# A change to a kernel

A Trainium2 kernel in Tile for eight cores. Each change is traced through the code before it is run; then its result is given, and at the end why.

## The inputs

From the reference program:

~~~python
D_MODEL = 1024
BATCH = 1
SEQ = 512
DEPTH = 2
CHUNK = 64
N_MIXERS = 2
N_A_LAYERS = (DEPTH + 1) // 2
N_B_LAYERS = DEPTH // 2
SGU_CHUNK = 2 * CHUNK
SGU_HALF = D_MODEL
SGU_GROUPS = 16
SGU_GROUP_DIM = SGU_HALF // SGU_GROUPS
RWKV_HEAD_DIM = 64
RWKV_HEADS = D_MODEL // RWKV_HEAD_DIM
DECAY_LORA = 64
AAA_LORA = 64
GATE_LORA = 160
GN_EPS = 64e-5
N_SHIFT_MIX = 6
FFN_DIM = 2816
CONV_WIDTH = 3
RMS_EPS = 1e-6
kernel_name = "hybrid_sgu_rwkv7_convffn_trunk"
_drawn_inputs = setup_float32
def setup_float32(seed: int = 0) -> dict:
    key = jax.random.key(0)
    ks = iter(jax.random.split(key, 40))
    f32 = jnp.float32
    def nrm(shape, scale):
        return jax.random.normal(next(ks), shape, f32) * scale
    def gain(shape):
        return 1.0 + 0.05 * jax.random.normal(next(ks), shape, f32)
    D, NA, NB = D_MODEL, N_A_LAYERS, N_B_LAYERS
    H2, F2 = 2 * SGU_HALF, 2 * FFN_DIM
    return {
        "x": nrm((BATCH, SEQ, D), 1.0),
        "norm_mix_g": gain((DEPTH, D)),
        "norm_ffn_g": gain((DEPTH, D)),
        "norm_final_g": gain((D,)),
        "sgu_w_in": nrm((NA, D, H2), D ** -0.5),
        "sgu_b_in": nrm((NA, H2), 0.02),
        "sgu_g_v": gain((NA, SGU_HALF)),
        "sgu_w_s": nrm((NA, SGU_GROUPS, SGU_CHUNK, SGU_CHUNK), 0.5 * SGU_CHUNK ** -0.5),
        "sgu_b_s": gain((NA, SGU_GROUPS, SGU_CHUNK)),
        "sgu_w_out": nrm((NA, SGU_HALF, D), SGU_HALF ** -0.5),
        "rwkv_mu": jax.random.uniform(next(ks), (NB, N_SHIFT_MIX, D), f32),
        "rwkv_w_r": nrm((NB, D, D), D ** -0.5),
        "rwkv_w_k": nrm((NB, D, D), D ** -0.5),
        "rwkv_w_v": nrm((NB, D, D), D ** -0.5),
        "rwkv_w_o": nrm((NB, D, D), D ** -0.5),
        "rwkv_w0": jax.random.uniform(next(ks), (NB, D), f32, minval=-6.0, maxval=-1.0),
        "rwkv_w1": nrm((NB, D, DECAY_LORA), 0.1 * D ** -0.5),
        "rwkv_w2": nrm((NB, DECAY_LORA, D), 0.1 * DECAY_LORA ** -0.5),
        "rwkv_a0": nrm((NB, D), 0.1),
        "rwkv_a1": nrm((NB, D, AAA_LORA), 0.1 * D ** -0.5),
        "rwkv_a2": nrm((NB, AAA_LORA, D), 0.1 * AAA_LORA ** -0.5),
        "rwkv_g1": nrm((NB, D, GATE_LORA), D ** -0.5),
        "rwkv_g2": nrm((NB, GATE_LORA, D), GATE_LORA ** -0.5),
        "rwkv_k_k": 0.85 + 0.05 * jax.random.normal(next(ks), (NB, D), f32),
        "rwkv_k_a": gain((NB, D)),
        "rwkv_r_k": nrm((NB, RWKV_HEADS, RWKV_HEAD_DIM), 0.1),
        "rwkv_ln_w": gain((NB, D)),
        "rwkv_ln_b": nrm((NB, D), 0.02),
        "ffn_w_up": nrm((DEPTH, D, F2), D ** -0.5),
        "ffn_conv_w": nrm((DEPTH, CONV_WIDTH, F2), CONV_WIDTH ** -0.5),
        "ffn_conv_b": nrm((DEPTH, F2), 0.02),
        "ffn_w_down": nrm((DEPTH, FFN_DIM, D), FFN_DIM ** -0.5),
    }
def setup_float32(seed=0):
    import zlib
    import numpy as np
    out = dict(_drawn_inputs(seed))
    spreads = {}
    factors = {'sgu_b_in': 3.023,
     'sgu_g_v': 4.26,
     'rwkv_w1': 8.0,
     'rwkv_w2': 8.0,
     'rwkv_a0': 3.486,
     'rwkv_a1': 8.0,
     'rwkv_a2': 8.0,
     'rwkv_ln_w': 2.834,
     'rwkv_ln_b': 8.0,
     'ffn_conv_b': 2.958}
    for name, (base, spread) in spreads.items():
        noise = np.random.default_rng([zlib.crc32(name.encode()), seed]).standard_normal(out[name].shape)
        drawn = base * np.exp(spread * noise) if base else spread * noise
        out[name] = __import__('jax').numpy.asarray(drawn.astype(out[name].dtype))
    for name, factor in factors.items():
        out[name] = (out[name] * factor).astype(out[name].dtype)
    return out
def setup_inputs():
    return {k: jnp.asarray(v).astype(jnp.bfloat16) for k, v in setup_float32(0).items()}
~~~

## The kernel

This version passes the check below. Parts that the changes do not touch are left out, as marked.

~~~python
import numpy as np
import ml_dtypes
from concourse import mybir
import concourse.bass as bass
BF = mybir.dt.bfloat16
F32 = mybir.dt.float32
AF = mybir.ActivationFunctionType
ALU = mybir.AluOpType
C8 = ("core_a", "core_b", "hbm")
G8 = [list(range(8))]
def input_shard_spec():
    return {
        "x": (None, C8, None),
        "sgu_w_s": (None, C8, None, None),
        "sgu_b_s": (None, C8, None),
        "sgu_g_v": (None, C8),
        "rwkv_w_r": (None, None, C8),
        "rwkv_w_k": (None, None, C8),
        "rwkv_w_v": (None, None, C8),
        "rwkv_w0": (None, C8),
        "rwkv_w2": (None, None, C8),
        "rwkv_a0": (None, C8),
        "rwkv_a2": (None, None, C8),
        "rwkv_g2": (None, None, C8),
        "rwkv_k_k": (None, C8),
        "rwkv_k_a": (None, C8),
        "rwkv_r_k": (None, C8, None),
        "rwkv_ln_w": (None, C8),
        "rwkv_ln_b": (None, C8),
        "ffn_w_down": (None, C8, None),
    }
PAD = 16
NT = 512
def _consts():
    cols = {}
    parts = []
    pos = 0
    def add(name, a):
        nonlocal pos
        full = np.zeros((128, a.shape[1]), np.float32)
        full[: a.shape[0]] = a
        cols[name] = (pos, a.shape[1])
        parts.append(full)
        pos += a.shape[1]
    i128 = np.eye(128)
    add("id", i128)
    add("ones", np.ones((128, 128)))
    blk = np.zeros((128, 128))
    blk[:64, :64] = 1
    blk[64:, 64:] = 1
    add("blk", blk)
    s = np.arange(128)[:, None]
    t = np.arange(128)[None, :]
    add("causal", (s <= t).astype(np.float32))
    s64 = np.arange(64)[:, None]
    t64 = np.arange(64)[None, :]
    two = np.eye(2)
    strict = np.kron(two, (s64 < t64).astype(np.float32))
    incl = np.concatenate([(s64 <= t64)] * 2, 0).astype(np.float32)
    add("m192", np.concatenate([strict, incl], 1))
    for b in (1, 2, 4, 8, 16, 32):
        add(
            f"lv{b}",
            np.kron(two, ((s64 // (2 * b) == t64 // (2 * b)) & ((s64 // b) % 2 == 0) & ((t64 // b) % 2 == 1)).astype(np.float32)),
        )
    add("lvT1", np.kron(two, ((s64 // 2 == t64 // 2) & (s64 % 2 == 1) & (t64 % 2 == 0)).astype(np.float32)))
    add("cen", np.eye(128) - blk / 64.0)
    sel = np.zeros((2, 128))
    sel[0, :64] = 1
    sel[1, 64:] = 1
    add("sel", sel)
    return np.concatenate(parts, 1).astype(ml_dtypes.bfloat16), cols
def kernel(tc, ins, outs):
    from contextlib import ExitStack
    with ExitStack() as ctx:
        _kernel(ctx, tc, ins, outs)
def _kernel(ctx, tc, ins, outs):
    nc = tc.nc
    out = outs[0]
    P = 128
    cst_np, cc = _consts()
    cst_d = nc.inline_tensor(cst_np, name="cst")
    wp = ctx.enter_context(tc.tile_pool(name="wp", bufs=1))
    sp = ctx.enter_context(tc.tile_pool(name="sp", bufs=1))
    ps = ctx.enter_context(tc.tile_pool(name="ps", bufs=8, space=bass.MemoryType.PSUM))
    def bank(name):
        return ps.tile([P, 512], F32, name=name, tag="ps")
    V, S, T, GP = nc.vector, nc.scalar, nc.tensor, nc.gpsimd
    def bcm(ap, n):
# ... lines 90 to 119 stand in the diff
        (16, ins["norm_final_g"].rearrange("(k p) -> k p", p=128)),
        (24, ins["rwkv_mu"][0].rearrange("m (k p) -> (m k) p", p=128)),
        (72, ins["rwkv_w0"][0:1, :]),
        (73, ins["rwkv_a0"][0:1, :]),
        (74, ins["rwkv_k_k"][0:1, :]),
        (75, ins["rwkv_k_a"][0:1, :]),
        (76, ins["rwkv_r_k"][0].rearrange("h n -> (h n)").unsqueeze(0)),
# ... lines 127 to 270 stand in the diff
        for k in range(8):
            T.matmul(o, ga[:, k, PAD + b * 128 : PAD + b * 128 + 128], win[:, k, 128:256], start=(k == 0), stop=False)
        T.matmul(o, ones1[:], bv[:], start=False, stop=True)
    vt = sp.tile([P, 4, 128], BF, name="vt")
    S.activation(vt[:].rearrange("p b c -> p (b c)"), pvt[:], AF.Gelu)
    vsq = sp.tile([P, 4, 128], F32, name="vsq")
    V.tensor_tensor(out=vsq[:], in0=vt[:], in1=vt[:], op=ALU.mult)
# ... lines 278 to 289 stand in the diff
    vrs = sp.tile([P, 4], F32, name="vrs")
    lnexp(vrs[:], vs[:], dict(bias=eps_r[:], scale=1.0 / 1024), dict(scale=-0.5), vln[:])
    vn = sp.tile([P, 4, 128], BF, name="vn")
    V.tensor_tensor(out=vn[:], in0=vt[:], in1=bci(vrs[:], 128), op=ALU.mult)
    pm = bank("pm")
# ... lines 295 to 305 stand in the diff
        out=ym[:], in0=pm[:].rearrange("p (b t) -> p b t", b=4), scalar=VA[:, 17:18], in1=bcm(bsb[:], 4), op0=ALU.mult, op1=ALU.add
# ... lines 307 to 414 stand in the diff
        p = bank(nm)
        for k in range(8):
            T.matmul(p[:], W1[i][:, k, :], ga[:, k, PAD:], start=(k == 0), stop=False)
        for k in range(8):
            T.matmul(p[:], W2[i][:, k, :], ga[:, k, PAD - 1 : PAD - 1 + NT], start=False, stop=(k == 7))
        return p
    TAGS = dict(yu="lw", bn="Lm", yln="kmx", yrs="kln", yc="tw", y="kk0", ysq="ksq", yg="hw")
    def st(name, dt=F32, shape=None):
        tag = TAGS.get(name, name)
        return rp.tile(shape or [P, 512], dt, name=name, tag=tag)
    bdz = {}
    for nm in ("AR", "BB", "KB", "VBc"):
        w_ = 192 if nm == "AR" else 128
        t_ = rp.tile([P, 8, w_], BF, name=nm)
        GP.memset(t_[:, :, 0:128], 0.0)
        bdz[nm] = t_
    AR, BB, KB, VBc = bdz["AR"], bdz["BB"], bdz["KB"], bdz["VBc"]
    rst = st("rst", BF)
    GP.memset(rst[:], 1.0)
    GP.memset(rst[:].rearrange("p (c t) -> p c t", c=8)[:, :, 0:1], 0.0)
    sv = st("sv", F32, [P, 6])
    V.tensor_scalar(out=sv[:, 0:2], in0=VT[:, 72:74], scalar1=0.5, scalar2=None, op0=ALU.mult)
    V.tensor_scalar(out=sv[:, 2:3], in0=VT[:, 74:75], scalar1=-1.0, scalar2=None, op0=ALU.mult)
    V.tensor_scalar(out=sv[:, 3:4], in0=VT[:, 75:76], scalar1=0.5, scalar2=None, op0=ALU.mult)
    V.tensor_scalar(out=sv[:, 4:5], in0=VT[:, 75:76], scalar1=-0.5, scalar2=1.0, op0=ALU.mult, op1=ALU.add)
    def c8(t):
        return t[:].rearrange("p (c t) -> p c t", c=8)
    def bd_mul(dst, x, y, engs):
        for h, e in enumerate(engs):
            o = slice(64 * h, 64 * h + 64)
            e.tensor_tensor(out=dst[o, :, o], in0=c8(x)[o], in1=c8(y)[o], op=ALU.mult)
    pk = mix_mm(1, "pk")
    kk0 = st("kk0", BF)
    V.tensor_scalar(out=kk0[:], in0=pk[:], scalar1=sv[:, 2:3], scalar2=None, op0=ALU.mult)
    ksq = st("ksq", BF)
    S.activation(ksq[:], kk0[:], AF.Square)
    pss = bank("pss")
    T.matmul(pss[:], CS("blk"), ksq[:], start=True, stop=True)
    hw = st("hw", BF)
    V.tensor_tensor(out=hw[:], in0=la[:, 0, PAD:], in1=la[:, 1, PAD - 1 : PAD - 1 + NT], op=ALU.add)
    S.activation(hw[0:64], hw[0:64], AF.Tanh)
    pwl = bank("pwl")
    T.matmul(pwl[:], wa2[0:64, :], hw[0:64, :], start=True, stop=True)
    pal = bank("pal")
    T.matmul(pal[:], wa2[64:128, :], hw[64:128, :], start=True, stop=True)
    tw = st("tw")
    S.activation(tw[:], pwl[:], AF.Tanh, bias=sv[:, 0:1], scale=0.5)
    ta = st("ta")
    S.activation(ta[:], pal[:], AF.Tanh, bias=sv[:, 1:2], scale=0.5)
    hg1 = st("hg1", BF)
    GP.tensor_tensor(out=hg1[:], in0=la[:, 2, PAD:], in1=la[:, 3, PAD - 1 : PAD - 1 + NT], op=ALU.add)
    hg2 = st("hg2", BF, [32, 512])
    GP.tensor_tensor(out=hg2[:], in0=la[:32, 4, PAD:], in1=la[:32, 5, PAD - 1 : PAD - 1 + NT], op=ALU.add)
    S.activation(hg1[:], hg1[:], AF.Tanh, scale=0.5)
    S.activation(hg2[:], hg2[:], AF.Tanh, scale=0.5)
    lw = st("lw")
    ce = -0.5 * float(np.exp(-0.5))
    V.tensor_scalar(out=lw[:], in0=tw[:], scalar1=ce, scalar2=ce, op0=ALU.mult, op1=ALU.add)
    L = st("L")
    V.tensor_tensor_scan(out=L[:], data0=rst[:], data1=lw[:], initial=0.0, op0=ALU.mult, op1=ALU.add)
    Lm = st("Lm")
    V.tensor_tensor(out=Lm[:], in0=L[:], in1=lw[:], op=ALU.subtract)
    an = st("an", BF)
    V.tensor_scalar(out=an[:], in0=ta[:], scalar1=-0.5, scalar2=-0.5, op0=ALU.mult, op1=ALU.add)
    kf = st("kf", BF)
    V.tensor_scalar(out=kf[:], in0=ta[:], scalar1=sv[:, 3:4], scalar2=sv[:, 4:5], op0=ALU.mult, op1=ALU.add)
    kmx = st("kmx")
    V.tensor_scalar(out=kmx[:], in0=pss[:], scalar1=1e-24, scalar2=None, op0=ALU.max)
# ... lines 483 to 494 left out
    V.tensor_tensor(out=kk[:], in0=kk0[:], in1=krs[:], op=ALU.mult)
    bb = st("bb", BF)
    V.tensor_tensor(out=bb[:], in0=kk[:], in1=an[:], op=ALU.mult)
# ... lines 498 to 500 left out
    V.tensor_tensor(out=AR[:, :, 128:192], in0=c8(pr_), in1=c8(e1), op=ALU.mult)
    kp = st("kp", BF)
    V.tensor_tensor(out=kp[:], in0=pk[:], in1=kf[:], op=ALU.mult)
    bd_mul(KB, kp, e3, (V, GP))
    GP.tensor_scalar(out=hg1[:], in0=hg1[:], scalar1=0.5, scalar2=0.5, op0=ALU.mult, op1=ALU.add)
    GP.tensor_scalar(out=hg2[:], in0=hg2[:], scalar1=0.5, scalar2=0.5, op0=ALU.mult, op1=ALU.add)
    rk = st("rk", BF)
    V.scalar_tensor_tensor(out=rk[:], in0=pr_[:], scalar=VT[:, 76:77], in1=kp[:], op0=ALU.mult, op1=ALU.mult)
# ... lines 509 to 529 left out
    V.tensor_tensor(out=Y[:], in0=MB[:, :, 0:128], in1=bcm(CS("lv1"), 8), op=ALU.mult)
    V.tensor_tensor(out=Y[:], in0=Y[:], in1=bcm(ID, 8), op=ALU.add)
    for hf in range(2):
# ... lines 533 to 535 left out
        V.tensor_tensor(out=sl4(X, hf), in0=v2(pma), in1=bcm(CS("lvT1"), 4), op=ALU.mult)
        V.tensor_tensor(out=sl4(X, hf), in0=sl4(X, hf), in1=bcm(ID, 4), op=ALU.add)
# ... lines 538 to 551 left out
        for hf in range(2):
# ... lines 553 to 557 left out
        for hf in range(2):
# ... lines 559 to 589 left out
    for q in range(4):
# ... lines 591 to 593 left out
        (S.copy if q % 2 else V.tensor_copy)(WU[:, 2 * q : 2 * q + 2].rearrange("p c v -> p (c v)"), pwu[:])
# ... lines 595 to 597 left out
    for hf in range(2):
        pgt = bank("pgt")
        phh = bank("phh")
        for c in range(4):
            c_ = hf * 4 + c
            f = slice(c * 128, c * 128 + 128)
            T.matmul(pgt[:, f], WU[:, c_, 0:128], BT[:, c_, :], start=True, stop=True)
        for c in range(4):
            c_ = hf * 4 + c
            f = slice(c * 128, c * 128 + 128)
            T.matmul(phh[:, f], BT[:, c_, :], WU[:, c_, 128:256], start=True, stop=False)
            T.matmul(phh[:, f], KT[:, c_, :], VB[:, c_, :], start=False, stop=True)
        V.tensor_tensor(out=sl4(GB, hf), in0=v2(pgt), in1=bcm(ID, 4), op=ALU.add)
        V.tensor_tensor(out=sl4(HB, hf), in0=v2(phh), in1=bci(PCt[:, 4 * hf : 4 * hf + 4], 128), op=ALU.mult)
    V.tensor_copy(SB[:, 1, :], HB[:, 0, :])
    for c in range(1, 7):
        pch = bank("pch")
        T.matmul(pch[:, :128], GB[:, c, :], SB[:, c, :], start=True, stop=True)
        V.scalar_tensor_tensor(
            out=SB[:, c + 1, :], in0=pch[:, :128], scalar=PCt[:, c : c + 1], in1=HB[:, c, :], op0=ALU.mult, op1=ALU.add
        )
    pre = bank("pre")
    pyu = bank("pyu")
    for c in range(8):
        f = slice(c * 64, c * 64 + 64)
        T.matmul(pre[:, f], WU[:, c, 0:128], MB[:, c, 128:192], start=True, stop=True)
    for c in range(8):
        f = slice(c * 64, c * 64 + 64)
# ... lines 626 to 628 left out
    V.tensor_tensor(out=RE[:], in0=pre[:].rearrange("p (c t) -> p c t", c=8), in1=AR[:, :, 128:192], op=ALU.add)
    yu = st("yu")
    S.copy(yu[:], pyu[:])
    pbn = bank("pbn")
    T.matmul(pbn[:], CS("blk"), rk[:], start=True, stop=True)
    bn = st("bn")
    V.tensor_tensor(out=bn[:], in0=pbn[:], in1=vT[:], op=ALU.mult)
    GP.tensor_scalar(out=bn[:], in0=bn[:], scalar1=VT[:, 78:79], scalar2=None, op0=ALU.add)
    pg = bank("pg")
    T.matmul(pg[:], g2a[:], hg1[:], start=True, stop=False)
    T.matmul(pg[:], g2b[:], hg2[:], start=False, stop=True)
    py_ = bank("py_")
    for c in range(1, 8):
        T.matmul(py_[:, c * 64 : c * 64 + 64], SB[:, c, :], RE[:, c, :], start=True, stop=True)
    y = st("y", BF)
    V.tensor_copy(y[:, 0:64], yu[:, 0:64])
    V.tensor_tensor(out=y[:, 64:], in0=py_[:, 64:], in1=yu[:, 64:], op=ALU.add)
    pcn = bank("pcn")
    T.matmul(pcn[:], CS("cen"), y[:], start=True, stop=True)
    ysq = st("ysq", BF)
    S.activation(ysq[:], pcn[:], AF.Square)
    pvr = bank("pvr")
    T.matmul(pvr[:], CS("blk"), ysq[:], start=True, stop=True)
    yln = st("yln")
    yrs = st("yrs")
    lnexp(yrs[:], pvr[:], dict(bias=eps_g[:], scale=1.0 / 64), dict(scale=-0.5), yln[:])
    yc = st("yc")
    V.scalar_tensor_tensor(out=yc[:], in0=pcn[:], scalar=VT[:, 77:78], in1=yrs[:], op0=ALU.mult, op1=ALU.mult)
# ... lines 657 to 674 stand in the diff
~~~

## The check

Each version is built for the chip and then run in the instruction-level simulator with its race detector on. The run must end, and the outputs must be finite and agree with the reference within bounds. A version can fail by a data race, a semaphore race, a deadlock, NaN or inf, wrong values, a read of memory that it has not written, or a refusal by the build. The simulator fills memory that was never written with NaN and refuses most reads of bytes that still belong to an earlier tile. Tile gives a tile its slot at its first write; tiles of one tag take their slots in the order in which the code first writes them, while other ready work may be reordered; a deadlock over slots is found when the kernel is built.

## Change 1, to the kernel above

~~~diff
--- before.py
+++ after.py
@@ -90,30 +90,129 @@
         return ap.unsqueeze(1).to_broadcast([ap.shape[0], n, ap.shape[1]])
     def bci(ap, n):
         return ap.unsqueeze(2).to_broadcast([ap.shape[0], ap.shape[1], n])
+    E = mybir.EngineType
+    MAN = {E.PE, E.Activation, E.DVE, E.Pool, E.SP}
+    ctx.enter_context(tc.manual_schedule(engines=MAN))
+    def gate(frm, to):
+        tc.add_manual_dep(
+            frm.ins, to.ins.name, mybir.DependencyInfo(mybir.DependencyClass.Sync, mybir.DependencyReason.DATA), reason="gate"
+        )
     SY = nc.sync
     xo = wp.tile([64, 1024], BF, name="xo")
     SY.dma_start(out=xo[:], in_=ins["x"][0])
     cst = wp.tile([P, cst_np.shape[1]], BF, name="cst_sb")
-    nc.scalar.dma_start(out=cst[:, 0:256], in_=cst_d[:, 0:256])
+    S.dma_start(out=cst[:, 0:256], in_=cst_d[:, 0:256])
     def CS(n):
         a, w = cc[n]
         return cst[:, a : a + w]
-    VRa = wp.tile([18, 128], BF, name="VRa")
-    nc.scalar.dma_start(out=VRa[0:16, :], in_=ins["norm_mix_g"].rearrange("l (k p) -> (l k) p", p=128))
+    VRa = wp.tile([16, 128], BF, name="VRa")
+    S.dma_start(out=VRa[:], in_=ins["norm_mix_g"].rearrange("l (k p) -> (l k) p", p=128))
     pid = SY.partition_id()
     win = wp.tile([P, 8, 256], BF, name="win")
     wsrc = ins["sgu_w_in"][0].rearrange("(k p) f -> p k f", p=128)
     SY.dma_start(out=win[:, :, 128:256], in_=wsrc[:, :, bass.ds(pid * 128 + 1024, 128)])
-    SY.dma_start(out=VRa[16:17, :], in_=ins["sgu_b_in"][0:1, bass.ds(pid * 128, 128)])
+    VRb = wp.tile([2, 128], BF, name="VRb")
+    bs = wp.tile([2, 128], BF, name="bs")
     bv = wp.tile([1, 128], BF, name="bv")
-    SY.dma_start(out=bv[:], in_=ins["sgu_b_in"][0:1, bass.ds(pid * 128 + 1024, 128)])
-    SY.dma_start(out=win[:, :, 0:128], in_=wsrc[:, :, bass.ds(pid * 128, 128)])
     wsr = wp.tile([P, 2, 128], BF, name="wsr")
-    nc.scalar.dma_start(out=wsr[:], in_=ins["sgu_w_s"][0].rearrange("g t s -> t g s"))
-    nc.scalar.dma_start(out=cst[:, 256:], in_=cst_d[:, 256:])
-    bs = wp.tile([2, 128], BF, name="bs")
-    nc.gpsimd.dma_start(out=VRa[17:18, :], in_=ins["sgu_g_v"][0:1, :])
-    nc.gpsimd.dma_start(out=bs[:], in_=ins["sgu_b_s"][0])
+    def load_sq(t, src):
+        src = src.rearrange("(k p) f -> p k f", p=128)
+        for k in range(8):
+            for q in range(2):
+                SY.dma_start(out=t[:, k, q * 512 : q * 512 + 512], in_=src[:, k, q * 512 : q * 512 + 512])
+    wup, wdn = [], []
+    def load_up(l):
+        t = wp.tile([P, 8, 2, 352], BF, name=f"wup{l}")
+        src = ins["ffn_w_up"][l].rearrange("(k p) (q f) -> p k q f", p=128, q=2)
+        for k in range(8):
+            SY.dma_start(out=t[:, k], in_=src[:, k, :, bass.ds(pid * 352, 352)])
+        wup.append(t)
+    def load_dn(l):
+        d = wp.tile([P, 3, 1024], BF, name=f"wdn{l}")
+        dsrc = ins["ffn_w_down"][l]
+        for i in range(3):
+            n = 128 if i < 2 else 96
+            for q in range(2):
+                SY.dma_start(out=d[:n, i, q * 512 : q * 512 + 512], in_=dsrc[i * 128 : i * 128 + n, q * 512 : q * 512 + 512])
+        wdn.append(d)
+    eps_r = wp.tile([P, 1], F32, name="eps_r")
+    V.memset(eps_r[:], 1e-6)
+    eps_g = wp.tile([P, 1], F32, name="eps_g")
+    V.memset(eps_g[:], 64e-5)
+    kkb = wp.tile([P, 1], F32, name="kkb")
+    V.memset(kkb[:], 0.5 * 20 * float(np.log(2.0)))
+    ones1 = wp.tile([1, 128], BF, name="ones1")
+    V.memset(ones1[:], 1.0)
+    CR = wp.tile([8, 2, 384], BF, name="CR")
+    GP.memset(CR[:], 0.0)
+    preload = lambda: S.preload_act_table_set("natural_log_exp_and_others")
+    preload()
+    hT = sp.tile([P, 8, 64], F32, name="hT")
+    def lnexp(dst, src, ln_kw, exp_kw, tmp):
+        S.activation(tmp, src, AF.Ln, **ln_kw)
+        S.activation(dst, tmp, AF.Exp, **exp_kw)
+    def gathered(name, n=8):
+        t = sp.tile([P, n, PAD + NT], BF, name=name, tag=f"hnA{n}", bufs=1)
+        V.memset(t[:, :, 0:PAD], 0.0)
+        return t
+    class Normed:
+        def __init__(self, nm, gt):
+            self.gt = gt
+            self.ga = gathered(nm)
+            self.hg = sp.tile([P, 8, 64], BF, name="hg", tag="hg", bufs=2)
+            self.sq = sp.tile([P, 8, 64], BF, name="sq", tag="sq")
+            self.rs = sp.tile([P, 64], BF, name="rs", tag="rs", bufs=2)
+            self.rsA = sp.tile([P, 512], BF, name="rsA", tag="rsA")
+            self.outs = [self.ga[:, :, PAD:], self.rsA[:]]
+        def begin(self, c, sems):
+            self.c, self.sems = c, sems
+            self.pst = bank("pst")
+            self.np_ = len(sems) - 1
+            self.w = 8 // self.np_
+        def ks(self, q):
+            return slice(self.w * q, self.w * q + self.w)
+        def send(self, q, h=None):
+            ks = self.ks(q)
+            h = hT[:, ks] if h is None else h
+            V.tensor_tensor(out=self.hg[:, ks], in0=h, in1=bci(self.gt[:, ks], 64), op=ALU.mult)
+            self.c.remote_dma_broadcast_einops(
+                self.ga[:, ks, PAD:], self.hg[:, ks], remote_sem=self.sems[q], repeat="R p k t -> S p k (R t)"
+            )
+            S.activation(self.sq[:, ks], h, AF.Square)
+        def stat(self, q):
+            for k in range(8)[self.ks(q)]:
+                T.matmul(self.pst[:, :64], CS("ones"), self.sq[:, k, :], start=(k == 0), stop=(k == 7))
+        def end(self):
+            ln = sp.tile([P, 64], F32, name="ln", tag="ln")
+            lnexp(self.rs[:], self.pst[:, :64], dict(bias=eps_r[:], scale=1.0 / 1024), dict(scale=-0.5), ln[:])
+            self.c.remote_dma_broadcast_einops(self.rsA[:], self.rs[:], remote_sem=self.sems[-1], repeat="R p t -> S p (R t)")
+            for q in range(self.np_):
+                self.c.wait_inc(self.sems[q], 16, acquire=[self.ga[:, self.ks(q), PAD:]])
+            self.c.wait_inc(self.sems[-1], 16, acquire=[self.rsA[:]])
+        def scale(self):
+            for q in range(4):
+                g = self.ga[:, 2 * q : 2 * q + 2, PAD:]
+                V.tensor_tensor(out=g, in0=g, in1=bcm(self.rsA[:], 2), op=ALU.mult)
+    pv = bank("pv")
+    T.matmul(pv[:, :16], VRa[:, :], CS("id")[:16, :16], start=True, stop=True)
+    VA = wp.tile([P, 18], F32, name="VA")
+    V.tensor_copy(VA[:, 0:16], pv[:, :16])
+    px = [bank("px"), bank("px")]
+    for k in range(8):
+        T.matmul(
+            px[k // 4][:, (k % 4) * 64 : (k % 4) * 64 + 64], xo[:, k * 128 : k * 128 + 128], CS("id")[:64, :64], start=True, stop=True
+        )
+    nA = Normed("ga0", VA[:, 0:8])
+    with tc.collective(replica_groups=G8, shared_outs=nA.outs, sems=3) as c:
+        nA.begin(c, c.sems)
+        for q in range(2):
+            nA.send(q, px[q][:, 0:256].rearrange("p (k t) -> p k t", k=4))
+        nA.stat(0)
+        nA.stat(1)
+        for q in range(2):
+            V.tensor_copy(hT[:, 4 * q : 4 * q + 4], px[q][:, 0:256].rearrange("p (k t) -> p k t", k=4))
+        nA.end()
+    ga = nA.ga
     VR = wp.tile([79, 128], BF, name="VR")
     rows = [
         (0, ins["norm_ffn_g"].rearrange("l (k p) -> (l k) p", p=128)),
@@ -127,144 +226,25 @@
         (77, ins["rwkv_ln_w"][0:1, :]),
         (78, ins["rwkv_ln_b"][0:1, :]),
     ]
+    GP.dma_start(out=VRb[1:2, :], in_=ins["sgu_g_v"][0:1, :])
+    GP.dma_start(out=bs[:], in_=ins["sgu_b_s"][0])
     for r0, src in rows:
-        nc.gpsimd.dma_start(out=VR[r0 : r0 + src.shape[0], :], in_=src)
-    CR = wp.tile([8, 2, 384], BF, name="CR")
-    V.memset(CR[:], 0.0)
+        GP.dma_start(out=VR[r0 : r0 + src.shape[0], :], in_=src)
+    SY.dma_start(out=bv[:], in_=ins["sgu_b_in"][0:1, bass.ds(pid * 128 + 1024, 128)])
+    SY.dma_start(out=VRb[0:1, :], in_=ins["sgu_b_in"][0:1, bass.ds(pid * 128, 128)])
+    SY.dma_start(out=wsr[:], in_=ins["sgu_w_s"][0].rearrange("g t s -> t g s"))
+    SY.dma_start(out=win[:, :, 0:128], in_=wsrc[:, :, bass.ds(pid * 128, 128)])
+    SY.dma_start(out=cst[:, 256:512], in_=cst_d[:, 256:512])
+    wout = wp.tile([P, 8, 1024], BF, name="wout", tag="wout")
+    load_sq(wout, ins["sgu_w_out"][0])
     SY.dma_start(out=CR[0:6, :, 0:352], in_=ins["ffn_conv_w"].rearrange("l j (q f) -> (l j) q f", q=2)[:, :, bass.ds(pid * 352, 352)])
     SY.dma_start(out=CR[6:8, :, 0:352], in_=ins["ffn_conv_b"].rearrange("l (q f) -> l q f", q=2)[:, :, bass.ds(pid * 352, 352)])
-    wout = wp.tile([P, 8, 1024], BF, name="wout", tag="wout")
-    def load_sq(t, src):
-        src = src.rearrange("(k p) f -> p k f", p=128)
-        for k in range(8):
-            for q in range(2):
-                SY.dma_start(out=t[:, k, q * 512 : q * 512 + 512], in_=src[:, k, q * 512 : q * 512 + 512])
-    load_sq(wout, ins["sgu_w_out"][0])
-    wup, wdn = [], []
-    def load_ffn(l):
-        t = wp.tile([P, 8, 2, 352], BF, name=f"wup{l}")
-        src = ins["ffn_w_up"][l].rearrange("(k p) (q f) -> p k q f", p=128, q=2)
-        for k in range(8):
-            SY.dma_start(out=t[:, k], in_=src[:, k, :, bass.ds(pid * 352, 352)])
-        d = wp.tile([P, 3, 1024], BF, name=f"wdn{l}")
-        dsrc = ins["ffn_w_down"][l]
-        for i in range(3):
-            n = 128 if i < 2 else 96
-            for q in range(2):
-                SY.dma_start(out=d[:n, i, q * 512 : q * 512 + 512], in_=dsrc[i * 128 : i * 128 + n, q * 512 : q * 512 + 512])
-        wup.append(t)
-        wdn.append(d)
-    load_ffn(0)
-    gate_from = []
-    wrkv = []
-    LW = wp.tile([P, 8, 288], BF, name="LW")
-    for a_, b_, nm in ((0, 64, "w1"), (64, 128, "a1"), (128, 288, "g1")):
-        i_ = SY.dma_start(out=LW[:, :, a_:b_], in_=ins[f"rwkv_{nm}"][0].rearrange("(k p) f -> p k f", p=128))
-        gate_from.append(i_)
-    for nm in ("r", "k", "v"):
-        t = wp.tile([P, 8, 128], BF, name=f"w{nm}")
-        for q in range(2):
-            SY.dma_start(
-                out=t[:, 4 * q : 4 * q + 4], in_=ins[f"rwkv_w_{nm}"][0, q * 512 : q * 512 + 512].rearrange("(k p) f -> p k f", p=128)
-            )
-        wrkv.append(t)
-    wa2 = wp.tile([P, 128], BF, name="wa2")
-    SY.dma_start(out=wa2[0:64], in_=ins["rwkv_w2"][0])
-    SY.dma_start(out=wa2[64:128], in_=ins["rwkv_a2"][0])
-    g2a = wp.tile([P, 128], BF, name="g2a")
-    g2b = wp.tile([32, 128], BF, name="g2b")
-    SY.dma_start(out=g2a[:], in_=ins["rwkv_g2"][0, 0:128, :])
-    SY.dma_start(out=g2b[:], in_=ins["rwkv_g2"][0, 128:160, :])
-    wo = wp.tile([P, 8, 1024], BF, name="wo", tag="wout")
-    load_sq(wo, ins["rwkv_w_o"][0])
-    load_ffn(1)
-    def gate(frm, to):
-        tc.add_manual_dep(
-            frm.ins, to.ins.name, mybir.DependencyInfo(mybir.DependencyClass.Sync, mybir.DependencyReason.DATA), reason="gate"
-        )
-    def after(frm, to):
-        tc.add_manual_dep(
-            frm.ins, to.ins.name, mybir.DependencyInfo(mybir.DependencyClass.NoSync, mybir.DependencyReason.DATA), reason="order"
-        )
-    eps_r = wp.tile([P, 1], F32, name="eps_r")
-    V.memset(eps_r[:], 1e-6)
-    eps_g = wp.tile([P, 1], F32, name="eps_g")
-    V.memset(eps_g[:], 64e-5)
-    kkb = wp.tile([P, 1], F32, name="kkb")
-    V.memset(kkb[:], 0.5 * 20 * float(np.log(2.0)))
-    ones1 = wp.tile([1, 128], BF, name="ones1")
-    V.memset(ones1[:], 1.0)
-    px = bank("px")
-    hT = sp.tile([P, 8, 64], F32, name="hT")
-    for k in range(8):
-        T.matmul(px[:, k * 64 : k * 64 + 64], xo[:, k * 128 : k * 128 + 128], CS("id")[:64, :64], start=True, stop=True)
-    V.tensor_copy(hT[:].rearrange("p k t -> p (k t)"), px[:])
-    pv = bank("pv")
-    T.matmul(pv[:, :18], VRa[:, :], CS("id")[:18, :18], start=True, stop=True)
-    VA = wp.tile([P, 18], F32, name="VA")
-    V.tensor_copy(VA[:], pv[:, :18])
-    def agather(dst, src, pattern, inc=16):
-        with tc.collective(replica_groups=G8, shared_outs=[dst], sems=1) as c:
-            c.remote_dma_broadcast_einops(dst, src, remote_sem=c.sems[0], repeat=pattern)
-            c.wait_inc(c.sems[0], 16, acquire=[dst])
-    def a2a(dst, src, pattern):
-        with tc.collective(replica_groups=G8, shared_outs=[dst], sems=1) as c:
-            c.remote_dma_broadcast_einops(dst, src, remote_sem=c.sems[0], rearrange=pattern)
-            c.wait_inc(c.sems[0], 16, acquire=[dst])
-    def lnexp(dst, src, ln_kw, exp_kw, tmp):
-        p = S.preload_act_table_set("natural_log_exp_and_others")
-        i1 = S.activation(tmp, src, AF.Ln, **ln_kw)
-        after(i1, p)
-        S.activation(dst, tmp, AF.Exp, **exp_kw)
-    def norm(gt, hn):
-        sq = sp.tile([P, 8, 64], BF, name="sq", tag="sq")
-        S.activation(sq[:], hT[:], AF.Square)
-        hg = sp.tile([P, 8, 64], F32, name="hg", tag="hg")
-        V.tensor_tensor(out=hg[:], in0=hT[:], in1=bci(gt, 64), op=ALU.mult)
-        pst = bank("pst")
-        for k in range(8):
-            T.matmul(pst[:, :64], CS("ones"), sq[:, k, :], start=(k == 0), stop=(k == 7))
-        ln = sp.tile([P, 64], F32, name="ln", tag="ln")
-        rs = sp.tile([P, 64], F32, name="rs", tag="rs")
-        lnexp(rs[:], pst[:, :64], dict(bias=eps_r[:], scale=1.0 / 1024), dict(scale=-0.5), ln[:])
-        for q in range(2):
-            V.tensor_tensor(out=hn[:, 4 * q : 4 * q + 4], in0=hg[:, 4 * q : 4 * q + 4], in1=bcm(rs[:], 4), op=ALU.mult)
-    def gathered(name, n=8):
-        t = sp.tile([P, n, PAD + NT], BF, name=name, tag=f"hnA{n}", bufs=1)
-        V.memset(t[:, :, 0:PAD], 0.0)
-        return t
-    def norm_gather(gt, name):
-        hn = sp.tile([P, 8, 64], BF, name="hn", tag="hn", bufs=2)
-        norm(gt, hn)
-        ga = gathered(name)
-        with tc.collective(replica_groups=G8, shared_outs=[ga[:, :, PAD:]], sems=2) as c:
-            for q in range(2):
-                ks = slice(4 * q, 4 * q + 4)
-                c.remote_dma_broadcast_einops(ga[:, ks, PAD:], hn[:, ks], remote_sem=c.sems[q], repeat="R p k t -> S p k (R t)")
-            for q in range(2):
-                ks = slice(4 * q, 4 * q + 4)
-                c.wait_inc(c.sems[q], 16, acquire=[ga[:, ks, PAD:]])
-        return hn, ga
-    wsT = wp.tile([P, 2, 128], BF, name="wsT")
-    pw = bank("pw")
-    for g in range(2):
-        T.matmul(pw[:, g * 128 : g * 128 + 128], wsr[:, g, :], CS("id"), start=True, stop=True)
-    V.tensor_tensor(out=wsT[:], in0=pw[:, :256].rearrange("p (g t) -> p g t", g=2), in1=bcm(CS("causal"), 2), op=ALU.mult)
-    bsb = wp.tile([P, 128], F32, name="bsb")
+    load_up(0)
+    load_dn(0)
     pb = bank("pb")
-    T.matmul(pb[:, :128], CS("sel")[:2, :], bs[:], start=True, stop=True)
-    V.tensor_copy(bsb[:], pb[:, :128])
-    _, ga = norm_gather(VA[:, 0:8], "ga0")
-    pv2 = bank("pv2")
-    T.matmul(pv2[:, :79], VR[:, :], CS("id")[:79, :79], start=True, stop=True)
-    VT = wp.tile([P, 79], F32, name="VT")
-    V.tensor_copy(VT[:], pv2[:, :79])
-    pc = bank("pc")
-    for q in range(2):
-        for t in range(3):
-            T.matmul(pc[:, (q * 3 + t) * 8 : (q * 3 + t) * 8 + 8], CR[:, q, t * 128 : t * 128 + 128], CS("id")[:8, :8], start=True, stop=True)
-    CT = wp.tile([P, 6, 8], F32, name="CT")
-    V.tensor_copy(CT[:].rearrange("p a b -> p (a b)"), pc[:, :48])
+    T.matmul(pb[:, 256:258], VRb[:, :], CS("id")[:2, :2], start=True, stop=True)
+    V.tensor_copy(VA[:, 16:18], pb[:, 256:258])
+    nA.scale()
     pvt = bank("pvt")
     for b in range(4):
         o = pvt[:, b * 128 : b * 128 + 128]
@@ -278,12 +258,23 @@
     vst = sp.tile([P, 4], F32, name="vst")
     V.tensor_reduce(out=vst[:], in_=vsq[:], axis=mybir.AxisListType.X, op=ALU.add)
     vall = sp.tile([P, 8, 4], F32, name="vall")
-    agather(vall[:], vst[:], "R p f -> S p R f")
+    with tc.collective(replica_groups=G8, shared_outs=[vall[:]], sems=1) as c:
+        c.remote_dma_broadcast_einops(vall[:], vst[:], remote_sem=c.sems[0], repeat="R p f -> S p R f")
+        c.wait_inc(c.sems[0], 16, acquire=[vall[:]])
     pu = bank("pu")
     for k in range(8):
         T.matmul(pu[:], win[:, k, 0:128], ga[:, k, PAD:], start=(k == 0), stop=(k == 7))
     uT = sp.tile([P, 512], BF, name="uT")
     S.activation(uT[:], pu[:], AF.Gelu, bias=VA[:, 16:17])
+    preload()
+    pw = bank("pw")
+    for g in range(2):
+        T.matmul(pw[:, g * 128 : g * 128 + 128], wsr[:, g, :], CS("id"), start=True, stop=True)
+    T.matmul(pb[:, :128], CS("sel")[:2, :], bs[:], start=True, stop=True)
+    wsT = wp.tile([P, 2, 128], BF, name="wsT")
+    V.tensor_tensor(out=wsT[:], in0=pw[:, :256].rearrange("p (g t) -> p g t", g=2), in1=bcm(CS("causal"), 2), op=ALU.mult)
+    bsb = wp.tile([P, 128], F32, name="bsb")
+    V.tensor_copy(bsb[:], pb[:, :128])
     vs = sp.tile([P, 4], F32, name="vs")
     V.tensor_reduce(out=vs[:], in_=vall[:].rearrange("p r b -> p b r"), axis=mybir.AxisListType.X, op=ALU.add)
     vln = sp.tile([P, 4], F32, name="vln")
@@ -295,11 +286,7 @@
     for b in range(4):
         for g in range(2):
             T.matmul(
-                pm[64 * g : 64 * g + 64, b * 128 : b * 128 + 128],
-                vn[:, b, g * 64 : g * 64 + 64],
-                wsT[:, g, :],
-                start=True,
-                stop=True,
+                pm[64 * g : 64 * g + 64, b * 128 : b * 128 + 128], vn[:, b, g * 64 : g * 64 + 64], wsT[:, g, :], start=True, stop=True
             )
     ym = sp.tile([P, 4, 128], F32, name="ym")
     V.scalar_tensor_tensor(
@@ -307,108 +294,178 @@
     )
     yT = sp.tile([P, 512], BF, name="yT")
     V.tensor_tensor(out=yT[:], in0=ym[:].rearrange("p b t -> p (b t)"), in1=uT[:], op=ALU.mult)
-    def out_proj(src, w, nm):
+    pv2 = bank("pv2")
+    T.matmul(pv2[:, :79], VR[:, :], CS("id")[:79, :79], start=True, stop=True)
+    pc = bank("pc")
+    for q in range(2):
+        for t in range(3):
+            T.matmul(pc[:, (q * 3 + t) * 8 : (q * 3 + t) * 8 + 8], CR[:, q, t * 128 : t * 128 + 128], CS("id")[:8, :8], start=True, stop=True)
+    VT = wp.tile([P, 79], F32, name="VT")
+    V.tensor_copy(VT[:], pv2[:, :79])
+    CT = wp.tile([P, 6, 8], F32, name="CT")
+    V.tensor_copy(CT[:].rearrange("p a b -> p (a b)"), pc[:, :48])
+    def out_proj(src, w, nm, gt):
         yr = sp.tile([P, 8, 64], BF, name=f"yr{nm}")
-        a2a(yr[:], src[:].rearrange("p (s t) -> p s t", s=8), "R p S t -> S p R t")
-        po = bank(f"po{nm}")
-        for d in range(8):
-            for r in range(8):
-                T.matmul(
-                    po[:, d * 64 : d * 64 + 64], w[:, r, d * 128 : d * 128 + 128], yr[:, r, :], start=(r == 0), stop=(r == 7)
+        n = Normed(f"g{nm}", gt)
+        with tc.collective(replica_groups=G8, shared_outs=[yr[:]] + n.outs, sems=6) as c:
+            c.remote_dma_broadcast_einops(
+                yr[:], src[:].rearrange("p (s t) -> p s t", s=8), remote_sem=c.sems[0], rearrange="R p S t -> S p R t"
+            )
+            c.wait_inc(c.sems[0], 16, acquire=[yr[:]])
+            n.begin(c, c.sems[1:])
+            pos = []
+            def mm(q):
+                po = bank(f"po{nm}")
+                for d in (2 * q, 2 * q + 1):
+                    for r in range(8):
+                        T.matmul(
+                            po[:, (d % 2) * 64 : (d % 2) * 64 + 64],
+                            w[:, r, d * 128 : d * 128 + 128],
+                            yr[:, r, :],
+                            start=(r == 0),
+                            stop=(r == 7),
+                        )
+                pos.append(po)
+            mm(0)
+            for q in range(4):
+                if q < 3:
+                    mm(q + 1)
+                hv = hT[:, 2 * q : 2 * q + 2]
+                V.tensor_tensor(out=hv, in0=pos[q][:, :128].rearrange("p (k t) -> p k t", k=2), in1=hv, op=ALU.add)
+                n.send(q)
+                n.stat(q)
+            n.end()
+        return n
+    def ffn(l, n, after_first=None, fold=None, nxt=None):
+        with tc.tile_pool(name=f"ff{l}", bufs=1, reuse_waits="tile") as fp:
+            return ffn_(l, n, after_first, fold, nxt, fp)
+    def ffn_(l, nin, after_first, fold, nxt, fp):
+        ga = nin.ga
+        nin.scale()
+        act = fp.tile([P, 3, 512], BF, name="act", tag="act")
+        cvs = []
+        def fin(t):
+            m = 128 if t < 2 else 96
+            sg = fp.tile([P, 512], F32, name="sg", tag="sg", bufs=2)
+            S.activation(sg[:m], cvs[2 * t][:m], AF.Silu)
+            V.tensor_tensor(out=act[:m, t], in0=sg[:m], in1=cvs[2 * t + 1][:m], op=ALU.mult)
+        for u in range(6):
+            t, part = u // 2, u % 2
+            m = 128 if t < 2 else 96
+            pz = bank("pz")
+            for k in range(8):
+                mm = T.matmul(
+                    pz[:m, :], wup[l][:, k, part, t * 128 : t * 128 + m], ga[:, k, PAD:], start=(k == 0), stop=(k == 7)
                 )
-        V.tensor_tensor(out=hT[:].rearrange("p k t -> p (k t)"), in0=po[:], in1=hT[:].rearrange("p k t -> p (k t)"), op=ALU.add)
-    out_proj(yT, wout, "s")
-    def ffn(l):
-        with tc.tile_pool(name=f"ff{l}", bufs=1, reuse_waits="tile") as fp:
-            ffn_(l, fp)
-    def ffn_(l, fp):
-        _, ga = norm_gather(VT[:, 8 * l : 8 * l + 8], f"gf{l}")
-        act = fp.tile([P, 3, 512], BF, name="act", tag="act")
-        for t in range(3):
-            n = 128 if t < 2 else 96
-            cv = []
-            for part in range(2):
-                pz = bank("pz")
-                for k in range(8):
-                    mm = T.matmul(
-                        pz[:n, :],
-                        wup[l][:, k, part, t * 128 : t * 128 + n],
-                        ga[:, k, PAD:],
-                        start=(k == 0),
-                        stop=(k == 7),
+            if u == 0 and after_first is not None:
+                after_first(mm)
+            def col(j):
+                return CT[:m, part * 3 + t, j : j + 1]
+            cv = fp.tile([P, 512], F32, name="cv", tag="cv", bufs=4)
+            S.activation(cv[:m], pz[:m], AF.Identity, bias=col(6 + l), scale=col(3 * l + 2))
+            V.scalar_tensor_tensor(out=cv[:m, 1:], in0=pz[:m, 0:511], scalar=col(3 * l + 1), in1=cv[:m, 1:], op0=ALU.mult, op1=ALU.add)
+            V.scalar_tensor_tensor(out=cv[:m, 2:], in0=pz[:m, 0:510], scalar=col(3 * l), in1=cv[:m, 2:], op0=ALU.mult, op1=ALU.add)
+            cvs.append(cv)
+            if part == 0 and t > 0:
+                fin(t - 1)
+        fin(2)
+        preload()
+        part_ = fp.tile([P, 8, 512], BF, name="part", tag="part")
+        rv = fp.tile([P, 4, 8, 2, 64], BF, name="rv", tag="rv")
+        n = nxt(fp)
+        with tc.collective(replica_groups=G8, shared_outs=[rv[:]] + n.outs, sems=4 + n.nsems) as c:
+            for d in range(8):
+                pd = bank("pd")
+                for t in range(3):
+                    m = 128 if t < 2 else 96
+                    T.matmul(pd[:], wdn[l][:m, t, d * 128 : d * 128 + 128], act[:m, t], start=(t == 0), stop=(t == 2))
+                (V.tensor_copy if d % 2 else S.copy)(part_[:, d], pd[:])
+                if fold is not None:
+                    fold(d)
+                if d % 2:
+                    q = d // 2
+                    c.remote_dma_broadcast_einops(
+                        rv[:, q], part_[:, 2 * q : 2 * q + 2], remote_sem=c.sems[q], rearrange="R p k (S t) -> S p R k t"
                     )
-                if l == 0 and t == 0 and part == 0:
-                    gate(gate_from[0], mm)
-                def col(j):
-                    return CT[:n, part * 3 + t, j : j + 1]
-                c = fp.tile([P, 512], F32, name="cv", tag="cv", bufs=4)
-                S.activation(c[:n], pz[:n], AF.Identity, bias=col(6 + l), scale=col(3 * l + 2))
-                V.scalar_tensor_tensor(
-                    out=c[:n, 1:], in0=pz[:n, 0:511], scalar=col(3 * l + 1), in1=c[:n, 1:], op0=ALU.mult, op1=ALU.add
+            for q in range(4):
+                c.wait_inc(c.sems[q], 16, acquire=[rv[:, q]])
+            n.begin(c, c.sems[4:])
+            for q in range(4):
+                pr = bank("pr")
+                for r in range(8):
+                    T.matmul(pr[:, :128], CS("id"), rv[:, q, r].rearrange("p k t -> p (k t)"), start=(r == 0), stop=(r == 7))
+                hv = hT[:, 2 * q : 2 * q + 2]
+                V.tensor_tensor(out=hv, in0=pr[:, :128].rearrange("p (k t) -> p k t", k=2), in1=hv, op=ALU.add)
+                n.send(q)
+                if q > 0:
+                    n.stat(q - 1)
+            n.stat(3)
+            n.end()
+        return n
+    Normed.nsems = 5
+    nf = out_proj(yT, wout, "s", VT[:, 0:8])
+    MU = lambda m: VT[:, 24 + 8 * m : 32 + 8 * m]
+    wrkv, W1, W2 = [], [], []
+    LW = wp.tile([P, 8, 288], BF, name="LW")
+    LWm = wp.tile([P, 8, 288], BF, name="LWm")
+    wa2 = wp.tile([P, 128], BF, name="wa2")
+    g2a = wp.tile([P, 128], BF, name="g2a")
+    g2b = wp.tile([32, 128], BF, name="g2b")
+    def rwkv_loads(mm):
+        for j, nm in enumerate(("k", "r", "v")):
+            t = wp.tile([P, 8, 128], BF, name=f"w{nm}")
+            for q in range(2):
+                i_ = SY.dma_start(
+                    out=t[:, 4 * q : 4 * q + 4], in_=ins[f"rwkv_w_{nm}"][0, q * 512 : q * 512 + 512].rearrange("(k p) f -> p k f", p=128)
                 )
-                V.scalar_tensor_tensor(
-                    out=c[:n, 2:], in0=pz[:n, 0:510], scalar=col(3 * l), in1=c[:n, 2:], op0=ALU.mult, op1=ALU.add
-                )
-                cv.append(c)
-            sg = fp.tile([P, 512], F32, name="sg", tag="sg", bufs=2)
-            S.activation(sg[:n], cv[0][:n], AF.Silu)
-            V.tensor_tensor(out=act[:n, t], in0=sg[:n], in1=cv[1][:n], op=ALU.mult)
-        part_ = fp.tile([P, 8, 512], BF, name="part", tag="part")
-        for d in range(8):
-            pd = bank("pd")
-            for t in range(3):
-                n = 128 if t < 2 else 96
-                T.matmul(pd[:], wdn[l][:n, t, d * 128 : d * 128 + 128], act[:n, t], start=(t == 0), stop=(t == 2))
-            if d % 2:
-                V.tensor_copy(part_[:, d], pd[:])
-            else:
-                S.copy(part_[:, d], pd[:])
-        rv = fp.tile([P, 2, 8, 4, 64], BF, name="rv", tag="rv")
-        with tc.collective(replica_groups=G8, shared_outs=[rv[:]], sems=2) as c:
-            for q in range(2):
-                c.remote_dma_broadcast_einops(
-                    rv[:, q], part_[:, 4 * q : 4 * q + 4], remote_sem=c.sems[q], rearrange="R p k (S t) -> S p R k t"
-                )
-            for q in range(2):
-                c.wait_inc(c.sems[q], 16, acquire=[rv[:, q]])
-        for q in range(2):
-            pr = bank("pr")
-            for r in range(8):
-                T.matmul(pr[:, :256], CS("id"), rv[:, q, r].rearrange("p k t -> p (k t)"), start=(r == 0), stop=(r == 7))
-            hv = hT[:, 4 * q : 4 * q + 4].rearrange("p k t -> p (k t)")
-            V.tensor_tensor(out=hv, in0=pr[:, :256], in1=hv, op=ALU.add)
-    ffn(0)
-    MU = lambda m: VT[:, 24 + 8 * m : 32 + 8 * m]
-    W1, W2 = [], []
-    LWm = wp.tile([P, 8, 288], BF, name="LWm")
-    for a, b, m in ((0, 64, 1), (64, 128, 4), (128, 288, 5)):
-        for k in range(0, 8, 4):
-            GP.tensor_tensor(
-                out=LWm[:, k : k + 4, a:b], in0=LW[:, k : k + 4, a:b], in1=bci(MU(m)[:, k : k + 4], b - a), op=ALU.mult
-            )
-    for k in range(0, 8, 2):
-        GP.tensor_tensor(out=LW[:, k : k + 2], in0=LW[:, k : k + 2], in1=LWm[:, k : k + 2], op=ALU.subtract)
-    LWn = LW
-    for i, (w, m) in enumerate(zip(wrkv, (0, 2, 3))):
-        a = wp.tile([P, 8, 128], BF, name=f"wm{i}")
-        b = w
-        V.tensor_tensor(out=a[:], in0=w[:], in1=bci(MU(m), 128), op=ALU.mult)
-        V.tensor_tensor(out=b[:], in0=w[:], in1=a[:], op=ALU.subtract)
-        W2.append(a)
-        W1.append(b)
-    hn, ga = norm_gather(VA[:, 8:16], "gr")
+                if j == 0 and q == 0:
+                    gate(i_, mm)
+            wrkv.append(t)
+        wrkv[0], wrkv[1] = wrkv[1], wrkv[0]
+        for a_, b_, nm in ((0, 64, "w1"), (64, 128, "a1"), (128, 288, "g1")):
+            SY.dma_start(out=LW[:, :, a_:b_], in_=ins[f"rwkv_{nm}"][0].rearrange("(k p) f -> p k f", p=128))
+        SY.dma_start(out=wa2[0:64], in_=ins["rwkv_w2"][0])
+        SY.dma_start(out=wa2[64:128], in_=ins["rwkv_a2"][0])
+        SY.dma_start(out=g2a[:], in_=ins["rwkv_g2"][0, 0:128, :])
+        SY.dma_start(out=g2b[:], in_=ins["rwkv_g2"][0, 128:160, :])
+        SY.dma_start(out=cst[:, 512:], in_=cst_d[:, 512:])
+        for i, m in enumerate((0, 2, 3)):
+            W2.append(wp.tile([P, 8, 128], BF, name=f"wm{i}"))
+            W1.append(wrkv[i])
+        for i, m in ((1, 2), (0, 0), (2, 3)):
+            GP.tensor_tensor(out=W2[i][:], in0=wrkv[i][:], in1=bci(MU(m), 128), op=ALU.mult)
+        for a, b, m in ((0, 64, 1), (64, 128, 4), (128, 288, 5)):
+            GP.tensor_tensor(out=LWm[:, :, a:b], in0=LW[:, :, a:b], in1=bci(MU(m), b - a), op=ALU.mult)
+    def rwkv_fold(d):
+        if d in (1, 2, 4):
+            i = (1, 0, 2)[(1, 2, 4).index(d)]
+            V.tensor_tensor(out=W1[i][:], in0=W1[i][:], in1=W2[i][:], op=ALU.subtract)
+        if d in (5, 6):
+            k = slice(4 * (d - 5), 4 * (d - 5) + 4)
+            V.tensor_tensor(out=LW[:, k], in0=LW[:, k], in1=LWm[:, k], op=ALU.subtract)
+    nr = ffn(0, nf, rwkv_loads, rwkv_fold, lambda fp: Normed("gr", VA[:, 8:16]))
+    ga = nr.ga
+    hn = sp.tile([P, 8, 64], BF, name="hn")
+    V.tensor_tensor(out=hn[:], in0=nr.hg[:], in1=bcm(nr.rs[:], 8), op=ALU.mult)
     pl = bank("pl")
     lo = sp.tile([P, 6, 64], BF, name="lo")
-    V.memset(lo[:], 0.0)
+    GP.memset(lo[:], 0.0)
     for j, (c0, n) in enumerate(((0, 128), (128, 128), (256, 32))):
-        for q, w in enumerate((LWn, LWm)):
+        for q, w in enumerate((LW, LWm)):
             o = pl[:n, (2 * j + q) * 64 : (2 * j + q) * 64 + 64]
             for k in range(8):
                 T.matmul(o, w[:, k, c0 : c0 + n], hn[:, k, :], start=(k == 0), stop=(k == 7))
-    V.tensor_copy(lo[:, 0:4].rearrange("p m t -> p (m t)"), pl[:, 0:256])
-    V.tensor_copy(lo[:32, 4:6].rearrange("p m t -> p (m t)"), pl[:32, 256:384])
+    S.copy(lo[:, 0:4].rearrange("p m t -> p (m t)"), pl[:, 0:256])
+    S.copy(lo[:32, 4:6].rearrange("p m t -> p (m t)"), pl[:32, 256:384])
     la = gathered("la", 6)
-    agather(la[:, :, PAD:], lo[:], "R p m t -> S p m (R t)")
+    with tc.collective(replica_groups=G8, shared_outs=[la[:, :, PAD:]], sems=1) as c:
+        c.remote_dma_broadcast_einops(la[:, :, PAD:], lo[:], remote_sem=c.sems[0], repeat="R p m t -> S p m (R t)")
+        c.wait_inc(c.sems[0], 16, acquire=[la[:, :, PAD:]])
+    nr.scale()
+    wo = wp.tile([P, 8, 1024], BF, name="wo", tag="wout")
+    load_sq(wo, ins["rwkv_w_o"][0])
+    load_up(1)
+    load_dn(1)
     rctx = tc.tile_pool(name="rp", bufs=1, reuse_waits="tile")
     rp = rctx.__enter__()
     def mix_mm(i, nm):
@@ -657,18 +714,56 @@
     V.tensor_tensor(out=yc[:], in0=yc[:], in1=bn[:], op=ALU.add)
     yg = st("yg", BF)
     V.tensor_tensor(out=yg[:], in0=pg[:], in1=yc[:], op=ALU.mult)
-    out_proj(yg, wo, "r")
+    nf = out_proj(yg, wo, "r", VT[:, 8:16])
     rctx.__exit__(None, None, None)
-    ffn(1)
-    op = ctx.enter_context(tc.tile_pool(name="op", bufs=1, reuse_waits="tile"))
-    fn = op.tile([P, 8, 64], BF, name="fn")
-    norm(VT[:, 16:24], fn)
-    fo = op.tile([64, 1024], BF, name="fo")
-    for hf in range(2):
-        pf = bank("pf")
-        for c in range(4):
-            T.matmul(pf[:64, c * 128 : c * 128 + 128], fn[:, hf * 4 + c, :], CS("id"), start=True, stop=True)
-        (S.copy if hf else V.tensor_copy)(fo[:, hf * 512 : hf * 512 + 512], pf[:64])
-    fa = op.tile([64, 8, 1024], BF, name="fa", tag="fa")
-    agather(fa[:], fo[:], "R p f -> S p R f")
-    nc.sync.dma_start(out=out[0].rearrange("(r p) f -> p r f", r=8), in_=fa[:])
+    class Final:
+        nsems = 3
+        def __init__(self, fp):
+            self.hg = sp.tile([P, 8, 64], BF, name="hgf", tag="hg", bufs=2)
+            self.sq = sp.tile([P, 8, 64], BF, name="sqf", tag="sq")
+            self.fo = fp.tile([P, 512], BF, name="fo")
+            self.fa = fp.tile([P, 8, 512], BF, name="fa")
+            self.rs = sp.tile([P, 1], F32, name="rsf")
+            self.ln = sp.tile([P, 1], F32, name="lnf")
+            self.rsA = sp.tile([P, 8, 1], F32, name="rsAf")
+            self.outs = [self.fa[:], self.rsA[:]]
+        def begin(self, c, sems):
+            self.c, self.sems = c, sems
+            self.pst = bank("pstf")
+            self.pf = [bank("pf"), bank("pf")]
+        def send(self, q):
+            ks = slice(2 * q, 2 * q + 2)
+            V.tensor_tensor(out=self.hg[:, ks], in0=hT[:, ks], in1=bci(VT[:, 16:24][:, ks], 64), op=ALU.mult)
+            S.activation(self.sq[:, ks], hT[:, ks], AF.Square)
+        def stat(self, q):
+            h = q // 2
+            o = slice(64 * h, 64 * h + 64)
+            for d in (2 * q, 2 * q + 1):
+                T.matmul(
+                    self.pf[h][o, (d % 4) * 128 : (d % 4) * 128 + 128], self.hg[:, d, :], CS("id"), start=True, stop=True
+                )
+                for j in range(2):
+                    T.matmul(
+                        self.pst[64 * j : 64 * j + 64, 0:1], self.sq[:, d, :], CS("ones")[:, 0:1], start=(d == 0), stop=(d == 7)
+                    )
+            if q % 2:
+                (S.copy if h else V.tensor_copy)(self.fo[o, :], self.pf[h][o, :])
+                self.c.remote_dma_broadcast_einops(self.fa[o], self.fo[o], remote_sem=self.sems[h], repeat="R p f -> S p R f")
+        def end(self):
+            c = self.c
+            lnexp(self.rs[:], self.pst[:, 0:1], dict(bias=eps_r[:], scale=1.0 / 1024), dict(scale=-0.5), self.ln[:])
+            c.remote_dma_broadcast_einops(self.rsA[:], self.rs[:], remote_sem=self.sems[2], repeat="R p f -> S p R f")
+            for h in range(2):
+                c.wait_inc(self.sems[h], 16, acquire=[self.fa[64 * h : 64 * h + 64]])
+            c.wait_inc(self.sems[2], 16, acquire=[self.rsA[:]])
+            dst = out[0].rearrange("(r p) (h f) -> h p r f", r=8, h=2)
+            fa = self.fa
+            for r in range(8):
+                if r % 2 == 0:
+                    V.tensor_scalar(out=fa[:, r], in0=fa[:, r], scalar1=self.rsA[:, r], scalar2=None, op0=ALU.mult)
+                else:
+                    S.activation(fa[:, r], fa[:, r], AF.Copy, scale=self.rsA[:, r])
+                if r % 2:
+                    for h in range(2):
+                        SY.dma_start(out=dst[h][:, r - 1 : r + 1], in_=fa[64 * h : 64 * h + 64, r - 1 : r + 1])
+    ffn(1, nf, None, None, Final)
~~~

### Trace

1. Hunks in order.
 - Setup hunk: `tc.manual_schedule(engines=MAN)` on all five engines; `VRa` shrinks to 16 rows; new `VRb` [2,128]; new class `Normed` (tags `hnA8`, `hg` bufs 2, `sq`, `rs` bufs 2, `rsA`); `px` becomes two banks; first gather uses three semaphores.
 - Load hunk: `cst` arrives in three pieces: 0:256, 256:512, and `512:` inside `rwkv_loads`; `wout`, `CR`, `load_up(0)`, `load_dn(0)` on SP; `pb` gets columns 256:258 for `VA[:, 16:18]`; `nA.scale()`.
 - SGU hunk: `pw`, the second `pb` matmul, `wsT`, `bsb` move after `pu`; `pv2`/`pc` move after `yT`.
 - `out_proj` hunk: one collective with six semaphores, four `po` banks, `Normed` inside.
 - `ffn` hunk: `rv` is [P,4,8,2,64]; semaphores 4 + `nsems`; hooks `after_first`, `fold`, `nxt`.
 - RWKV hunk: weight loads and mixes in `rwkv_loads`/`rwkv_fold`; `wo`, `load_up(1)`, `load_dn(1)` after `la`.
 - Tail hunk: `Final` with `pf` ×2, `pstf`, `fo`, `fa`, `rsA` [P,8,1].

2. First gather. Does every `hT` block get its statistic? `begin` gets three semaphores, so `np_` = 2 and `w` = 4. `send(0)` covers k 0..3 from `px[0]`, `send(1)` covers 4..7 from `px[1]`; `stat(0)` runs k = 0..3 with start at 0, `stat(1)` runs 4..7 with stop at 7. One group, one bank, all of `sq` written first by `S.activation(self.sq[:, ks], h, AF.Square)`. The identity and ones it uses are columns 0:256 of `cst`, written by the first ScalarE-queue DMA. Both VectorE and ScalarE read `px[q]`; the Trainium skill's PSUM page counts two reading engines in one bank and quadrant as a collision, and Tile orders any same-bank pair of two engines within one tile. No fault here.

3. `VA` columns. `VRb` row 0 is `sgu_b_in`, row 1 is `sgu_g_v`; `pb[:, 256:258]` transposes them with `CS("id")[:2, :2]`, giving column 16 the bias and 17 the gain. The readers `VA[:, 16:17]` in the Gelu and `VA[:, 17:18]` in `ym` agree with the old columns. The later `pb[:, :128]` group sits in the same bank with its own `start=True`, but columns 256:258 are a finished group, and clearing bits leaves data alone. Closed.

4. Constants: who writes each column before its first read? `add` advances `pos` by `a.shape[1]`. The order gives: `id` 0:128, `ones` 128:256, `blk` 256:384, `causal` 384:512, `m192` 512:704 (128 + 64 wide), six `lv` tables 704:1472, `lvT1` 1472:1600, `cen` 1600:1728, `sel` 1728:1856. `_consts` is untouched by the diff.
 The three writers are `S.dma_start(out=cst[:, 0:256], ...)`, `SY.dma_start(out=cst[:, 256:512], ...)`, and `SY.dma_start(out=cst[:, 512:], in_=cst_d[:, 512:])`. The old code loaded `cst[:, 256:]` before any of these readers; the new code splits it.
 `causal` is read by `wsT`, and 384:512 was sent before that: covered. `blk` is covered as well.
 `sel` is read by `T.matmul(pb[:, :128], CS("sel")[:2, :], bs[:], start=True, stop=True)`. That matmul stands just after `pw`, before `vs`. Its bytes are columns 1728:1856, partitions 0:2.

5. Can the `cst[:, 512:]` DMA come first? It is inside `rwkv_loads(mm)`, which is called only from `ffn_` by `after_first(mm)` when `u == 0`, and `ffn(0, nf, rwkv_loads, ...)` is called after `out_proj(yT, ...)` has been traced. So in code order the read precedes the write, and Tile would make the DMA wait for the read as a write after read. Furthermore the first of the SP loads there has `gate(i_, mm)`. The direction of that edge follows the old `after(i1, p)`, where the Ln follows the preload: `frm` waits for `to`. Hence SP holds at the first `wk` load until the up-projection matmul, which depends on `nf`, which depends on `yT`, which depends on `ym`, which reads `bsb`, which reads `pb[:, :128]`. Both the trace order and the data chain put the `sel` read first on every schedule.

6. Do those bytes hold anything? `cst` is one `wp` tile with its own tag, `bufs=1`, first written at 0:256; no other tile shares the slot, and no memset covers it. Columns 1728:1856 were never written, so the simulator holds NaN there. The matmul contracts two partitions of it with `bs`, so `pb[:, :128]` becomes NaN, `V.tensor_copy(bsb[:], pb[:, :128])` carries it to `ym`, `yT` and the residual. This is a read of unwritten memory, certain on all eight cores.

7. Remaining places: `out_proj`. Six semaphores: `sems[0]` for `yr`, five for `Normed`, so `np_` = 4, `w` = 2. q = 0: `mm(0)`, `mm(1)`, add `pos[0]`, send k 0..1; q = 2: `mm(3)`; q = 3: no more, add `pos[3]`, k 6..7. Live banks are `pst` and two `po`, under eight. The `ga` memset of the new `hnA8` tile waits only for earlier PE reads (`pvt`, `pu`), so no cycle on the in-order queues.

8. RWKV mixes. `wrkv` is filled k, r, v and swapped to r, k, v; `W2[1]` uses `MU(2)`, `W2[0]` `MU(0)`, `W2[2]` `MU(3)`, as before. `rwkv_fold` at d = 1, 2, 4 subtracts indices 1, 0, 2; d = 5, 6 subtract `LW` k 0..3 and 4..7. GpSimd products precede these in the code and touch only SBUF. `wo` takes the slot of `wout`, whose last reader is the earlier `out_proj`. Nothing there waits on something later in its own queue.

9. `Final`. `pst[64 * j : 64 * j + 64, 0:1]` runs two interleaved groups in one bank, j = 0 on quadrants 0–1 and j = 1 on quadrants 2–3. The skill's PSUM page makes the zero region bank × quadrants written, so the second start does not clear the first. `pf[h][o]` takes d 0..3 for h = 0 and 4..7 for h = 1; `fo[o]` and `fa[o]` match, and `rsA[:, r]` is [P,1] per row. The output view `h p r f` with pairs r-1:r+1 covers 0..7. Sound.

10. Space. `fp` holds roughly 41 KiB with `fo` and `fa`; `wp` plus `sp` come to roughly 120 KiB. Those three together are well clear of the limit; `rp`, open with `wp` and `sp` while `fp` is closed, is larger and leaves only about 1 KiB.

11. Weighing. The only fault traced is the `sel` read before `cst[:, 512:]` arrives; it needs no particular timing and occurs before the first residual update. NaN in the output would be its consequence, so the never-written read should be met first. The forecast is a failure of that kind.

Verdict before the run: it reads memory that it has not written, or goes out of bounds (chance of passing: 4 in 100).

### Result

The version read memory that it had not written, or went out of bounds.

~~~text
concourse.bass_interp.WorkerFailure: Worker process crashed during simulation: 1 (exit code 1), 2 (exit code 1), 3 (exit code 1), 4 (exit code 1), 5 (exit code 1), 6 (exit code 1), 7 (exit code 1), 8 (exit code 1)
Worker 1 raised RuntimeError: Attempt to read data for sbuf tensor cst_sb_107 (id: 7) accessed memory that's uninitialized
(The other workers' errors are in this exception's `raised`, and on stderr.)
~~~

## Trying a fix

Steps 4 to 6 found it: the message's `cst_sb` is the tile `cst`, and its uninitialized bytes are `sel`, columns 1728:1856, which only the late `cst[:, 512:]` load wrote. A repair must write them before the `pb[:, :128]` matmul; the other late columns can stay late.

~~~diff
--- before.py
+++ after.py
@@ -236,4 +236,5 @@
     SY.dma_start(out=win[:, :, 0:128], in_=wsrc[:, :, bass.ds(pid * 128, 128)])
     SY.dma_start(out=cst[:, 256:512], in_=cst_d[:, 256:512])
+    SY.dma_start(out=cst[:, 1728:], in_=cst_d[:, 1728:])
     wout = wp.tile([P, 8, 1024], BF, name="wout", tag="wout")
     load_sq(wout, ins["sgu_w_out"][0])
@@ -429,5 +430,5 @@
         SY.dma_start(out=g2a[:], in_=ins["rwkv_g2"][0, 0:128, :])
         SY.dma_start(out=g2b[:], in_=ins["rwkv_g2"][0, 128:160, :])
-        SY.dma_start(out=cst[:, 512:], in_=cst_d[:, 512:])
+        SY.dma_start(out=cst[:, 512:1728], in_=cst_d[:, 512:1728])
         for i, m in enumerate((0, 2, 3)):
             W2.append(wp.tile([P, 8, 128], BF, name=f"wm{i}"))
~~~

The four loads now cover 0:256, 256:512, 512:1728 and 1728:1856 with neither gap nor overlap, and `sel` is written before its matmul in code order. The patch adds one DMA and no space. Steps 7 to 10 found no second fault in the banks, the gathers or `Final`, but the run stopped early, so a fault in the longer collectives or in the manual schedule may still be hidden. A pass is the likelier outcome. Chance of passing: 76 in 100.

The patched version passed the check.

The pass confirms that `sel` is written before `T.matmul(pb[:, :128], ...)` reads it, and no second fault showed; the patched version was not run on a chip. The patch cures the fault: the operand now holds its constants. It gives up only the late arrival of 128 columns, at the price of one more DMA, and 512:1728 still arrives late.

## Why change 1 failed

The deciding rule, from the code and the message, is that each byte range of `cst` that is read needs an earlier writer: loading part of `cst` does not cover the rest. Before the change, `nc.scalar.dma_start(out=cst[:, 256:], in_=cst_d[:, 256:])`, issued earlier, protected the `sel` read. A chip would be harmed too (not run): the operand would be whatever SBUF held, and it feeds `bsb`, `ym` and the residual.

The trace in hindsight. The forecast before the first run was right. Steps 4 and 5 decided it; the column sums recount correctly, ending at 1856.

Step 6 is false in "`pb[:, :128]` becomes NaN": the simulator refused the read itself, so no NaN is shown to travel. Its "certain on all eight cores" fits eight crashed workers, though only worker 1's message is printed.

Step 7 is false in "waits only for earlier PE reads (`pvt`, `pu`)": the earlier tile in the `hnA8` slot also has the collective's writes and the VectorE writes of `nA.scale()` among its accessors, all earlier, so no cycle follows.

Step 5's gate direction is an inference; the trace order alone settles the read first. The trace named no second fault, and the patched version passed without one.

To carry over. When one load of a packed constant tile is split and a piece is moved later, compute each table's column range and check that every reader of that range comes after the piece that holds it.
